# A change to a kernel

A Trainium2 kernel in raw Bass for eight cores. Each change is traced through the code before it is run; then its result is given, and at the end why.

## The inputs

From the reference program:

~~~python
D_MODEL = 2048
BATCH = 1
SEQ = 16384
DEPTH = 1
DEC_BATCH = 4
DEC_SEQ = 2048
PAST_LEN = 128
ATTN_WIDTH = D_MODEL // 2
HEAD_DIM = 64
N_HEADS = ATTN_WIDTH // HEAD_DIM
POOL_WIDTH = D_MODEL - ATTN_WIDTH
POOL_WINDOWS = (2, 4, 8, 16)
N_POOL_GROUPS = len(POOL_WINDOWS)
POOL_GROUP = POOL_WIDTH // N_POOL_GROUPS
DILATED_PATTERNS = ((128, 1), (512, 4), (2048, 16))
D_FF = 4 * D_MODEL
IN_WIDTH = 3 * ATTN_WIDTH + POOL_WIDTH
EPS = 1e-6
NEG = -1e30
kernel_name = "hybrid_dilated_attn_multiscale_pool_encoder"
def setup_inputs(seed: int = 0) -> dict:
    key = jax.random.key(seed)
    ks = jax.random.split(key, 11)
    f32 = jnp.float32
    x_prompt = jax.random.normal(ks[0], (BATCH, SEQ, D_MODEL), f32)
    x_sample = jax.random.normal(ks[1], (DEC_BATCH, DEC_SEQ, D_MODEL), f32)
    ln1_g = 1.0 + 0.02 * jax.random.normal(ks[2], (DEPTH, D_MODEL), f32)
    w_in = jax.random.normal(ks[3], (DEPTH, D_MODEL, IN_WIDTH), f32) * D_MODEL ** -0.5
    pool_w = jax.random.normal(ks[4], (DEPTH, N_POOL_GROUPS, POOL_GROUP, POOL_GROUP), f32) * POOL_GROUP ** -0.5
    pool_scale = 1.0 + 0.1 * jax.random.normal(ks[5], (DEPTH, POOL_WIDTH), f32)
    w_out = jax.random.normal(ks[6], (DEPTH, D_MODEL, D_MODEL), f32) * D_MODEL ** -0.5
    ln2_g = 1.0 + 0.02 * jax.random.normal(ks[7], (DEPTH, D_MODEL), f32)
    w1 = jax.random.normal(ks[8], (DEPTH, D_MODEL, D_FF), f32) * D_MODEL ** -0.5
    w2 = jax.random.normal(ks[9], (DEPTH, D_FF, D_MODEL), f32) * D_FF ** -0.5
    final_g = 1.0 + 0.02 * jax.random.normal(ks[10], (D_MODEL,), f32)
    return {"x_prompt": x_prompt, "x_sample": x_sample, "ln1_g": ln1_g, "w_in": w_in,
            "pool_w": pool_w, "pool_scale": pool_scale, "w_out": w_out, "ln2_g": ln2_g,
            "w1": w1, "w2": w2, "final_g": final_g}
~~~

## The kernel

This version passes the check below. Parts that the changes do not touch are left out, as marked.

~~~python
import contextlib
import numpy as np
import concourse.bass as bass
import concourse.mybir as mybir
from concourse.bass_utils import run_bass_kernel_spmd
F32 = mybir.dt.float32
BF16 = mybir.dt.bfloat16
U8 = mybir.dt.uint8
AF = mybir.ActivationFunctionType
ALU = mybir.AluOpType
D = 2048
DFF = 8192
EPS = 1e-6
NCORES = 8
KB = 1024
NREG = 7168
SEQ = [2, 3, 4, 5, 6, 7, 0, 1, 8, 9]
UNIT_ROW = (0, 1024, 4096)
HOME = {0: 0, 1: 1024, 2: 2048, 3: 5120, 4: 6144}
ROW_R2, ROW_L3 = 3072, 4096
NSTEP = 96
NSTEPS = 3 * NSTEP
LAG = 3
NPAIR = 24
KINDS = (16, 1, 4)
def step_of(i):
    u, r = divmod(i, NSTEP)
    hp, st = divmod(r, 12)
    return u, hp, st, KINDS[st % 3], st // 3
WEIGHT = {"K": 8, "Q": 8, "V": 8, "U": 8, "OP": 8, "F1": 8, "F2": 8, "MX": 2, "UH": 2, "S2": 2, "SF": 2}
# ... lines 31 to 34 left out
    for ev in dense:
# ... lines 36 to 45 left out
    def keys(s, following):
        for m in range(8):
            evs.extend([("K", s, m, 0), ("K", s, m, 1)])
            if m == 3:
                evs.extend([("S", s), ("R", s)])
                if s == 9:
                    evs.append(("SH",))
            if m % 2 == 1 and following and (s or m in (3, 5)):
                evs.append(("X", s + 1, m // 2 if s else (m + 1) // 2))
    def values(s, following):
        for j in range(4):
            for n in range(2):
                evs.extend([("V", s, j, n, 0), ("V", s, j, n, 1)])
            if following:
                evs.append(("X", s + 1, j))
    def queries(u):
        for m in range(8):
            for half in range(2):
                evs.extend([("Q", u, m, half, 0), ("Q", u, m, half, 1)])
# ... lines 65 to 79 left out
def stage_pooling():
    evs, pool = [("UH", m) for m in range(8)], []
    for G in range(12):
        u, g = divmod(G, 4)
        tiles = [(0, 0), (1, 0), (0, 1), (1, 1)] if u and not g else [(0, 0), (0, 1), (1, 0), (1, 1)]
        for n, (mm, half) in enumerate(tiles):
            while pool and pool[0][1] <= 2 * G + mm - 2:
                evs.append(pool.pop(0))
            for p in range(2):
                evs.append(("U", u, 2 * g + mm, half, p))
                if pool:
                    evs.append(pool.pop(0))
            mixing = ("MX", G - 2, 1, n) if n < 2 else ("MX", G - 1, 0, n - 2)
            if mixing[1] >= 0:
                while any(po[1] <= 2 * mixing[1] + 1 for po in pool):
# ... lines 95 to 101 left out
def stage_unit(u):
    a, last = [], None
    for m in range(16):
        for half in range(2):
            a.append(("OP", u, m, half, 0))
            if last:
                a.append(("SQ1", u) + last)
            a.append(("OP", u, m, half, 1))
            last = (m, half)
            if u == 0 and m in (2, 3):
                a.append(("MX", 11, m - 2, half))
    a.append(("SQ1", u) + last)
    fn = [("FN", u - 1, m, half) for m in range(16) for half in range(2)] if u else []
    for hf in range(2):
        for f in range(32):
            for half in range(2):
                a += [("F1", u, 32 * hf + f, half, 0), ("F1", u, 32 * hf + f, half, 1)]
                if fn and f >= 8 and not hf:
                    a.append(fn.pop(0))
            if not hf and f == 5:
                a += [("S2", u, 0), ("S2", u, 1)]
        last = None
        for m in range(16):
            for half in range(2):
                for p in range(4):
                    a.append(("F2", u, hf, m, half, p))
                    if p == 1 and hf and last:
                        a.append(("SQ2", u) + last)
                last = (m, half)
        if hf:
            a += [("SQ2", u) + last, ("SF", u, 0), ("SF", u, 1)]
    return a
PRE = 4
def program_order():
    p1 = stage_projection()
    pb, pool = stage_pooling()
    out = p1 + pb[:16] + spread(pb[16:], 0, NSTEP, 4)
    at = NSTEP
    for k in range(PRE):
        out.append(("AT", at + k))
        if k < 2:
            out.append(("MX", 10, 1, k))
        out += pool[2 * k:2 * k + 2]
    out += pool[2 * PRE:]
    at += PRE
    for u in range(3):
        d = stage_unit(u)
        end = (u + 2) * NSTEP + LAG if u < 2 else at
        if end > at:
            out += spread(d[:-50], at, end, 2) + d[-50:]
            at = end
        else:
            out += d
    return out, len(p1)
ORDER, P1_LEN = program_order()
SPLIT = {"K": 2, "Q": 2, "V": 2, "U": 2, "OP": 2, "F1": 2, "F2": 4}
ON_ACT = ("V", "S", "R", "SH", "MX", "F1", "S2", "SF")
ON_DVE = ("K", "Q", "UH", "U", "OP", "F2")
def group_of(ev):
    return ev[:-1] if ev[0] in SPLIT else ev
def count_groups():
    no, bk, before, evicted = {}, {}, {}, {}
    turn = {}
    n = {"act": 0, "dve": 0}
    for pos, ev in enumerate(ORDER):
        if ev[0] not in ON_ACT and ev[0] not in ON_DVE:
            continue
        g = group_of(ev)
        if g not in no:
            no[g] = len(no)
            bk[g] = no[g] % 8 if pos < P1_LEN else 6 + no[g] % 2
            before[g] = turn.get(bk[g])
            e = "act" if ev[0] in ON_ACT else "dve"
            n[e] += 1
            evicted[g] = (e, n[e])
            turn[bk[g]] = evicted[g]
        if pos < P1_LEN:
            end1 = (len(no), dict(n))
    return no, bk, before, evicted, end1
NO, BANK, BEFORE, EVICTED, END1 = count_groups()
def count_x():
    uses = {}
    for pos, ev in enumerate(ORDER):
        g = group_of(ev)
        if ev[0] in ("OP", "F2", "FN") and g not in uses:
            uses[g] = len(uses)
    return uses
NXB = 5
XUSE = count_x()
def count_w():
    tiles, first, last = {}, {}, {}
    for pos, ev in enumerate(ORDER):
        keys = []
        if ev[0] == "OP":
            keys = [("WO", ev[1], ev[2])]
        elif ev[0] == "F1":
            keys = [("W1", ev[1], ev[2])]
        elif ev[0] == "F2":
            keys = [("W2", ev[1], ev[2], ev[3], c) for c in range(2)]
        for k in keys:
            if k not in tiles:
                tiles[k] = len(tiles)
            last[tiles[k]] = NO[group_of(ev)] + 1
    return tiles, last
NWR = 6
WNO, WLAST = count_w()
WLIST = list(WNO)
def k_stores(s):
    return sum(2 if t in (4, 5) else 1 for t in range(s))
def v_copies(s, j):
    per = (0, 0, 1, 1, 1, 1, 2, 2, 0, 0)
    return sum(4 * per[t] for t in range(s)) + per[s] * j
def sums_of(t):
    return 8 * (t // 8) + max(t % 8, 1)
def v_stores(vt):
    return sum(1 for t in range(vt % 2, vt, 2) if t // 4 not in (6, 7))
class Engine:
    def __init__(self, e):
        self.e, self.seen = e, {}
    def wait_ge(self, s, v):
        if v > 0 and self.seen.get(s.name, 0) < v:
            self.seen[s.name] = v
            self.e.wait_ge(s, v)
def build_program():
    nc = bass.Bass("TRN2", target_bir_lowering=False)
    def din(name, shape, dt=F32):
        return nc.dram_tensor(name, list(shape), dt, kind="ExternalInput").ap()
    def dsc(name, shape, dt):
        return nc.dram_tensor(name, list(shape), dt).ap()
# ... lines 231 to 244 left out
    y = nc.dram_tensor("y", [3, 16, 2, 128, 512], F32, kind="ExternalOutput").ap()
    KT = dsc("KT", [8, 128, NREG], BF16)
    VA = dsc("VA", [NREG, 2048], BF16)
    QT = dsc("QT", [3, 8, 128, 1024], BF16)
    HB = dsc("HB", [6, 128, 8192], BF16)
    RRD = dsc("RRD", [6, 128, 512], F32)
    CAT = dsc("CAT", [3, 16, 128, 1024], BF16)
    X1D = dsc("X1D", [3, 16, 2, 128, 512], F32)
    X2D = dsc("X2D", [3, 16, 2, 128, 512], F32)
    WTB = dsc("WTB", [8, 128, 1536], BF16)
    stack = contextlib.ExitStack()
    TOP = 206 * KB + 512
    arena = stack.enter_context(nc.sbuf_tensor("arena", [128, TOP], U8))
    def view(off, shape, dt):
        n = 1
        for v in shape[1:]:
            n *= v
        nbytes = n * (4 if dt == F32 else 2)
        assert off % 4 == 0 and off + nbytes <= TOP, (off, nbytes)
        ap = arena[:, off:off + nbytes].bitcast(dt)
        if len(shape) == 3:
            ap = ap.rearrange("p (a b) -> p a b", b=shape[2])
        elif len(shape) == 4:
            ap = ap.rearrange("p (a b c) -> p a b c", b=shape[2], c=shape[3])
        return ap
    def small(name, shape, dt=F32):
        return stack.enter_context(nc.sbuf_tensor(name, shape, dt))
    def sem(name):
        return stack.enter_context(nc.semaphore(name))
    def sems(name, n):
        return [sem("%s%d" % (name, k)) for k in range(n)]
    g1, g2, gf = small("g1_sb", [128, 16]), small("g2_sb", [128, 16]), small("gf_sb", [128, 16])
    psc, vx, mab = small("psc_sb", [128, 8]), small("vx_sb", [128, 40]), small("mab_sb", [128, 2])
# ... lines 278 to 281 left out
    ps = stack.enter_context(nc.psum_tensor("ps", [128, 4096], F32))
    def bank(b):
        return ps[:, 512 * b:512 * b + 512]
    WQ = view(0, [128, 8, 16, 128], BF16)
# ... lines 286 to 289 left out
    WK = view(64 * KB, [128, 8, 16, 128], BF16)
# ... lines 291 to 296 left out
    WV = view(148 * KB, [128, 2, 16, 512], BF16)
# ... lines 298 to 300 left out
    WU = view(0, [128, 8, 16, 128], BF16)
    hU = [view(32 * KB + 16 * KB * k, [128, 16, 512], BF16) for k in range(3)]
    UTW = 1040
    ut = [view(80 * KB + 4160 * k, [128, UTW], F32) for k in range(2)]
    sa = view(80 * KB + 8320, [128, UTW], F32)
    xh = view(96 * KB, [128, 16, 48], F32)
# ... lines 307 to 313 left out
    mxs = [view(138 * KB + 2 * KB * k, [128, 1024], BF16) for k in range(2)]
    rrU = [view((134, 142)[k] * KB, [128, 2, 512], F32) for k in range(2)]
    uh = view(93 * KB, [128, 8, 48], F32)
    R = [view(32 * KB * k, [128, 16, 1024], BF16) for k in range(3)]
# ... lines 318 to 331 left out
    wt = [view(o + 3 * KB * k, [128, 1536], BF16) for k in range(2)]; o += 6 * KB
    NPT = 4
    pt = [view(o + 2 * KB * k, [128, 1024], BF16) for k in range(NPT)]; o += 2 * KB * NPT
    rc = view(o, [128, 1024], F32); o += 4 * KB
    aost = view(o, [128, 1024], BF16); o += 2 * KB
    assert o <= TOP, o
    def xk(m, half):
        n = 2 * m + half
        base = 32 * KB * ((2 + 2) % 3) if n < 16 else 150 * KB
        return view(base + 2 * KB * (n % 16), [128, 512], F32)
    c_ld = sems("c_ld", 6)
    c_one = sem("c_one")
    c_wtb = sem("c_wtb")
    wk_ld, wq_ld, wu_ld = sems("wk_ld", 8), sems("wq_ld", 8), sem("wu_ld")
    wv_ld = sems("wv_ld", 2)
    x_ld = sems("x_ld", 2)
    sq_rdy, h_rdy, acc_op = sem("sq_rdy"), sem("h_rdy"), sem("acc_op")
    dn = sem("dn")
    ev_act, ev_dve = sem("ev_act"), sem("ev_dve")
    ln_rdy = sem("ln_rdy")
    rr_rdy, rv_rdy = sem("rr_rdy"), sem("rv_rdy")
    k_st, kd_rdy, kd_st = sem("k_st"), sem("kd_rdy"), sems("kd_st", 2)
    ka_st, va_st = sems("ka_st", 2), sem("va_st")
    q_st = sems("q_st", 4)
    v1_rdy, v_st, vd_rdy, vd_st = sem("v1_rdy"), sems("v_st", 2), sem("vd_rdy"), sems("vd_st", 2)
    hb_st, rr_st = sems("hb_st", 2), sems("rr_st", 2)
    xh_ld, sqh_rdy, acch_op, hh_rdy, rh_rdy = [sem(n) for n in ("xh_ld", "sqh_rdy", "acch_op", "hh_rdy", "rh_rdy")]
    hu_ld, ru_ld = sems("hu_ld", 3), sems("ru_ld", 2)
    ed_ld = sem("ed_ld")
    pw_ld = sem("pw_ld")
    uh_cp, pl_d, pl_p = sem("uh_cp"), sem("pl_d"), sem("pl_p")
    mx_st = sems("mx_st", 2)
    k_ld, q_ld, wt_ld = sems("k_ld", 2), sems("q_ld", 2), sems("wt_ld", 2)
    v1_ld, v4_ld, v16_ld = sems("v1_ld", 4), sems("v4_ld", 4), sems("v16_ld", 2)
    sc_full, ex_rdy, pr_rdy, pv_done = [sem(n) for n in ("sc_full", "ex_rdy", "pr_rdy", "pv_done")]
    rc_rdy, o_rdy = sem("rc_rdy"), sem("o_rdy")
    ao_st = sem("ao_st")
    z_set = sem("z_set")
    cat_ld = sems("cat_ld", 4)
    w_ld = sems("w_ld", NWR)
    xb_ld, xb_st = sems("xb_ld", NXB), sems("xb_st", NXB)
    s2_rdy, h2_rdy = sem("s2_rdy"), sem("h2_rdy")
    as_op, r2_rdy = sem("as_op"), sem("r2_rdy")
    a_rdy = sem("a_rdy")
    xa_rdy = sem("xa_rdy")
    sf_rdy, af_op, rf_rdy = sem("sf_rdy"), sem("af_op"), sem("rf_rdy")
    y_rdy, yk_st = sem("y_rdy"), sem("yk_st")
    def evicted(q, g):
        e, n = EVICTED[g]
        q.wait_ge(ev_act if e == "act" else ev_dve, n)
    def end_of_projection(q):
        q.wait_ge(dn, END1[0])
        q.wait_ge(ev_act, END1[1]["act"])
        q.wait_ge(ev_dve, END1[1]["dve"])
    def free_h(s):
        if s in (2, 4):
            return NO["Q", s // 2, 7, 1] + 1
        return NO["V", s, 3, 1] + 1
    XST, per_slot = {}, [0] * NXB
    for g, k in XUSE.items():
        if not (g[0] == "F2" and g[1] == 2 and g[2] == 1):
            per_slot[k % NXB] += 1
        XST[k] = per_slot[k % NXB]
    XLIST, XLAST = list(XUSE), per_slot
    F2NO = {}
    for g in XUSE:
        if g[0] == "F2":
            F2NO[g] = len(F2NO)
    OPNO = {}
    for g in XUSE:
        if g[0] == "OP":
            OPNO[g] = len(OPNO)
    F1NO = {}
    for g in NO:
        if g[0] == "F1":
            F1NO[g] = len(F1NO)
    FNNO = {}
    for g in XUSE:
        if g[0] == "FN":
            FNNO[g] = len(FNNO)
    SQNO, SQFREE = {}, []
    nas = naf = 0
    for g in XUSE:
        if g[0] == "OP" and g[2] > 0:
            nas += 1
            SQNO[g] = len(SQFREE)
            SQFREE.append((0, nas))
        elif g[0] == "F2" and g[2] == 1 and g[3] > 0:
            naf += 1
            SQNO[g] = len(SQFREE)
            SQFREE.append((1, naf))
    def sq_free(q, n):
        if n >= 2:
            which, count = SQFREE[n - 2]
            q.wait_ge(af_op if which else as_op, count)
    def aT(u, f, half):
        f %= 32
        reg = R[u % 3] if f < 16 else R[(u + 1) % 3]
        return reg[:, f % 16, 512 * half:512 * half + 512]
    def acc_bank(hl, c2):
        return bank(2 + 2 * hl + c2)
    def score_ops(i):
        u, hp, st, d, part = step_of(i)
        K, Q = kt[hp % 2], qt[hp % 2]
        Q16 = Q.rearrange("p h (c i) -> p h c i", i=64)
        ops = []
        if d == 1:
            for v in (2 * part, 2 * part + 1):
                S = bank(v % 2).rearrange("p (h c i) -> p h c i", h=2, i=16)
# ... lines 441 to 445 left out
        elif d == 4:
            c = part
            Qr = Q[:, :, (c % 2) * 512:(c % 2) * 512 + 512].rearrange("p h (r w i) -> p w h r i", w=2, i=64)[:, c // 2]
            def keys(k):
                b = 768 + 512 * k + c
                return K[:, b:b + 509:4]
            S = bank(0).rearrange("p (h r i) -> p h r i", h=2, i=64)
            ops.append((keys(2), Qr[:, :, :, 32:64], S[:, :, :, 0:32]))
            ops.append((keys(0), Qr[:, :, :, 0:32], S[:, :, :, 32:64]))
            ops.append((keys(1), Qr, bank(1).rearrange("p (h r i) -> p h r i", h=2, i=64)))
        else:
            for ci in range(4):
                c = 2 * part + ci % 2 + 8 * (ci // 2)
                q0 = (c % 2) * 512 + (c // 2) * 64
                ops.append((K[:, c:c + 2033:16], Q[:, :, q0:q0 + 64],
                            bank(0)[:, 128 * ci:128 * ci + 128].rearrange("p (h i) -> p h i", h=2)))
            for c2 in range(2):
                c = 2 * part + c2
                two = Q16.rearrange("p h (b a c) i -> p h b a c i", b=2, a=2)[:, :, c2, :, part, :]
                ops.append((K[:, 2048 + c:2048 + c + 1017:8], two,
                            bank(1)[:, 256 * c2:256 * c2 + 256].rearrange("p (h a i) -> p h a i", h=2, a=2)))
        return ops
    def value_ops(i):
        u, hp, st, d, part = step_of(i)
        P = pt[i % NPT]
# ... lines 471 to 504 left out
    def pe_program(e):
# ... lines 506 to 524 left out
        def score(i):
            u, hp, st, d, part = step_of(i)
            n = i // 12
            if i == 0:
                end_of_projection(q)
            q.wait_ge(ex_rdy, i)
            if st == 0:
                q.wait_ge(k_ld[n % 2], 16 * (n // 2 + 1))
                q.wait_ge(q_ld[n % 2], 32 * (n // 2 + 1))
            for keys, queries, out in score_ops(i):
                ins = e.matmul(out, lhsT=keys, rhs=queries, start=True, stop=True, skip_group_check=True)
            ins.then_inc(sc_full, 1)
        def open_bank(g):
            if BEFORE[g] is not None:
                eng, n = BEFORE[g]
                q.wait_ge(ev_act if eng == "act" else ev_dve, n)
            return bank(BANK[g])
        q.wait_ge(c_one, 2)
        for ev in ORDER:
# ... lines 544 to 602 left out
            elif kind == "MX":
                G, dtl, half = ev[1:4]
                q.wait_ge(pw_ld, 16)
                q.wait_ge(pl_p, 2 * G + 2)
                for cc in range(2):
                    ins = e.matmul(out, lhsT=pw[:, G % 4, cc, 128 * dtl:128 * dtl + 128],
# ... lines 609 to 620 left out
            elif kind == "F1":
# ... lines 622 to 624 left out
                for kc in range(8 * part, 8 * part + 8):
                    if f == 0:
                        q.wait_ge(h2_rdy, OPNO["OP", u, kc, half] + 1)
                    ins = e.matmul(out, lhsT=wr[t % NWR][:, kc, :],
                                   rhs=R[(u + 2) % 3][:, kc, 512 * half:512 * half + 512],
# ... lines 630 to 634 left out
            elif kind == "F2":
# ... lines 636 to 639 left out
                for k in range(8 * part, 8 * part + 8):
                    if m == 0:
                        q.wait_ge(a_rdy, F1NO["F1", u, 32 * hf + k, half] + 1)
                    ins = e.matmul(out, lhsT=wr[t % NWR][:, k % 16, :], rhs=aT(u, k, half),
                                   start=(k == 0), stop=(k == 31))
            elif kind == "SF":
                u, half = ev[1:3]
                q.wait_ge(af_op, 30 * (u + 1))
# ... lines 648 to 650 left out
    def act_program(e):
        q = Engine(e)
        def reciprocals(n):
            q.wait_ge(pv_done, 12 * n + 12)
            for hl in range(2):
                if n:
                    q.wait_ge(o_rdy, 2 * (n - 1) + hl + 1)
                r = rc[64 * hl:64 * hl + 64, :]
                e.activation(out=r, in_=ps[64:128, 1024 + 1024 * hl:2048 + 1024 * hl],
                             func=AF.Ln).then_inc(ln_rdy, 1)
                q.wait_ge(ln_rdy, 2 * n + hl + 1)
                e.activation(out=r, in_=r, func=AF.Exp, scale=-1.0).then_inc(rc_rdy, 1)
        q.wait_ge(c_one, 3)
        for ev in ORDER:
# ... lines 665 to 668 left out
            if kind == "X":
                n = 4 * ev[1] + ev[2]
                q.wait_ge(x_ld[n % 2], 16 * (n // 2 + 1))
                for k in range(2):
                    t = 2 * n + k
                    if t >= 2:
                        q.wait_ge(acc_op, sums_of(t - 2))
                    e.activation(out=sqx[k], in_=xc[n % 2][:, 2 * k:2 * k + 2, :], func=AF.Square).then_inc(sq_rdy, 1)
            elif kind == "XH":
                q.wait_ge(xh_ld, 16)
                e.activation(out=sqh, in_=xh, func=AF.Square).then_inc(sqh_rdy, 1)
            elif kind == "AT":
                i = ev[1]
                if i < NSTEPS:
                    q.wait_ge(sc_full, i + 1)
                    if i >= NPT:
                        q.wait_ge(pv_done, i - NPT + 1)
                    e.activation(out=pt[i % NPT], in_=ps[:, 0:1024], func=AF.Exp,
                                 scale=0.125).then_inc(ex_rdy, 1)
                if i >= LAG and (i - LAG) % 12 == 11:
                    reciprocals((i - LAG) // 12)
            elif kind == "S":
                q.wait_ge(dn, NO[g] + 1)
                e.activation(out=lnrow, in_=bank(BANK[g]), func=AF.Ln, scale=1.0 / D,
                             bias=epsc[0:128, 0:1]).then_inc(ev_act, 1)
            elif kind == "R":
                s = ev[1]
                q.wait_ge(dn, NO[g] + 1)
                e.activation(out=lnr, in_=bank(BANK[g])[:, 0:4], func=AF.Ln, scale=1.0 / D,
                             bias=epsc[0:128, 0:1]).then_inc(ev_act, 1)
                evicted(q, ("S", s))
                if s >= 2:
                    evicted(q, ("Q", s // 2 - 1, 7, 1) if s - 2 < 6 else ("K", s - 2, 7))
                    if s - 2 < 6:
                        q.wait_ge(rr_st[s % 2], 16 * ((s - 2) // 2 + 1))
                e.activation(out=rrow[s % 2], in_=lnrow, func=AF.Exp, scale=-0.5).then_inc(rr_rdy, 1)
                evicted(q, g)
                e.activation(out=rv[:, 4 * s:4 * s + 4], in_=lnr, func=AF.Exp, scale=-0.5).then_inc(rv_rdy, 1)
            elif kind == "V":
                s, j, n = ev[1:4]
                vt = 4 * s + j
                q.wait_ge(dn, NO[g] + 1)
                if n == 0:
                    q.wait_ge(k_st, 16 * 2)
                    q.wait_ge(rv_rdy, s + 1)
                    q.wait_ge(v_st[vt % 2], 16 * v_stores(vt))
                    if vt >= 2:
                        q.wait_ge(vd_rdy, v_copies((vt - 1) // 4, (vt - 1) % 4))
                e.activation(out=vst[vt % 2][:, 8 * n:8 * n + 8, 0:64],
                             in_=bank(BANK[g]).rearrange("p (a b) -> p a b", b=64), func=AF.Copy,
                             scale=rv[:, vt:vt + 1]).then_inc(ev_act, 1)
            elif kind == "SH":
                q.wait_ge(dn, NO[g] + 1)
                e.activation(out=acch, in_=bank(BANK[g])[:, 0:48], func=AF.Ln, scale=1.0 / D,
                             bias=epsc[0:128, 0:1]).then_inc(ev_act, 1)
                evicted(q, g)
                e.activation(out=rh, in_=acch, func=AF.Exp, scale=-0.5).then_inc(rh_rdy, 1)
            elif kind == "MX":
                G, dtl, half = ev[1:4]
                mo = 2 * G + dtl
                q.wait_ge(dn, NO[g] + 1)
                if half == 0:
                    end_of_projection(q)
                    q.wait_ge(c_ld[3], 16)
                    q.wait_ge(mx_st[mo % 2], 16 * (mo // 2))
                e.activation(out=mxs[mo % 2][:, 512 * half:512 * half + 512], in_=bank(BANK[g]), func=AF.Copy,
                             scale=psc[:, mo % 8:mo % 8 + 1]).then_inc(ev_act, 1)
            elif kind == "SQ1":
                u, m, half = ev[1:4]
                g = ("OP", u, m, half)
                x = xb[XUSE[g] % NXB]
                evicted(q, g)
                if m == 0:
                    q.wait_ge(c_ld[1], 16)
                    if u:
                        evicted(q, ("F2", u - 1, 1, 15, 1))
                    e.activation(out=accs[half], in_=x, func=AF.Square).then_inc(s2_rdy, 1)
                else:
                    n = SQNO[g]
                    sq_free(q, n)
                    e.activation(out=sq[n % 2], in_=x, func=AF.Square).then_inc(s2_rdy, 1)
                if u == 0 and m == 8:
                    q.wait_ge(pl_p, 24)
                e.activation(out=R[(u + 2) % 3][:, m, 512 * half:512 * half + 512], in_=x, func=AF.Copy,
                             scale=g2[:, m:m + 1]).then_inc(h2_rdy, 1)
                e.dma_start(out=X1D[u, m, half], in_=x).then_inc(xb_st[XUSE[g] % NXB], 16)
            elif kind == "SQ2":
                u, m, half = ev[1:4]
                g = ("F2", u, 1, m, half)
                x = xk(m, half) if u == 2 else xb[XUSE[g] % NXB]
                q.wait_ge(xa_rdy, F2NO[g] + 1)
                if m == 0:
                    q.wait_ge(y_rdy, 32 * u)
                    e.activation(out=accf[half], in_=x, func=AF.Square).then_inc(sf_rdy, 1)
                else:
                    n = SQNO[g]
                    sq_free(q, n)
                    e.activation(out=sq[n % 2], in_=x, func=AF.Square).then_inc(sf_rdy, 1)
                if u < 2:
                    e.dma_start(out=X2D[u, m, half], in_=x).then_inc(xb_st[XUSE[g] % NXB], 16)
            elif kind == "F1":
                n = F1NO[g]
                q.wait_ge(dn, NO[g] + 1)
                if n >= 2:
                    q.wait_ge(a_rdy, n - 1)
                else:
                    q.wait_ge(mx_st[0], 16 * 12)
                    q.wait_ge(mx_st[1], 16 * 12)
                e.activation(out=rl[n % 2], in_=bank(BANK[g]), func=AF.Relu).then_inc(ev_act, 1)
            elif kind in ("S2", "SF"):
                u, half = ev[1:3]
                buf = accs[half] if kind == "S2" else accf[half]
                q.wait_ge(dn, NO[g] + 1)
                e.activation(out=buf, in_=bank(BANK[g]), func=AF.Ln, scale=1.0 / D,
                             bias=epsc[0:128, 0:1]).then_inc(ev_act, 1)
                evicted(q, g)
                if kind == "S2":
                    e.activation(out=buf, in_=buf, func=AF.Exp, scale=-1.0).then_inc(r2_rdy, 1)
                else:
                    e.activation(out=buf, in_=buf, func=AF.Exp, scale=-0.5).then_inc(rf_rdy, 1)
    def dve_program(e):
        q = Engine(e)
        adds = 0
        def normalise(n):
            if n:
                q.wait_ge(ao_st, 16 * n)
            for hl in range(2):
                q.wait_ge(rc_rdy, 2 * n + hl + 1)
                o = aost[64 * hl:64 * hl + 64, :].rearrange("p (i c b) -> p i c b", c=8, b=2)
                acc_hl = ps[0:64, 1024 + 1024 * hl:2048 + 1024 * hl]
                r = rc[64 * hl:64 * hl + 64, :]
                e.tensor_tensor(out=o, in0=acc_hl.rearrange("p (b c i) -> p i c b", b=2, i=64),
                                in1=r.rearrange("p (b c i) -> p i c b", b=2, i=64), op=ALU.mult).then_inc(o_rdy, 1)
        q.wait_ge(c_ld[0], 16)
        for ev in ORDER:
# ... lines 804 to 807 left out
            if kind == "X":
# ... lines 809 to 815 left out
                for k in range(4):
                    ins = e.tensor_scalar(out=hh_p[s % 2][:, 4 * c + k, :], in0=xc[n % 2][:, k, :],
                                          scalar1=g1[:, 4 * c + k:4 * c + k + 1], scalar2=None, op0=ALU.mult)
                ins.then_inc(h_rdy, 1)
                for k in range(2):
# ... lines 821 to 831 left out
            elif kind == "K":
# ... lines 833 to 835 left out
                if m == 0 and s >= 2:
                    q.wait_ge(k_st, 16 * k_stores(s))
                e.tensor_tensor(out=kst[s][:, m, :], in0=bank(BANK[g]), in1=rrow[s % 2], op=ALU.mult).then_inc(ev_dve, 1)
                if m % 2 and s in (2, 3, 6, 7):
                    n = 4 * (s - 2 if s < 4 else s - 4) + m // 2
                    q.wait_ge(kd_st[n % 2], 16 * min(n // 2, 4))
                    q.wait_ge(ka_st[n % 2], 16 * (n // 2 - 4))
                    q.wait_ge(c_ld[5], 16)
                    evicted(q, g)
                    col = 0 if s < 4 else 1
                    e.tensor_scalar(out=kdup[n % 2], in0=kst[s][:, m - 1:m + 1, :], scalar1=mab[:, col:col + 1],
                                    scalar2=None, op0=ALU.mult).then_inc(kd_rdy, 1)
            elif kind == "Q":
                u, m, half = ev[1:4]
# ... lines 850 to 854 left out
                o = qst[n % 4].rearrange("p (b c i) -> p b c i", c=8, i=64)[:, :, :, 32 * half:32 * half + 32]
                e.tensor_tensor(out=o, in0=bank(BANK[g]).rearrange("p (i c b) -> p b c i", c=8, b=2),
                                in1=rrow[half].rearrange("p (i c b) -> p b c i", c=8, b=2),
                                op=ALU.mult).then_inc(ev_dve, 1)
            elif kind == "V" and ev[3] == 0:
                vt = 4 * ev[1] + ev[2]
# ... lines 861 to 866 left out
                e.tensor_scalar(out=vst[vt % 2][:, :, 64:128], in0=ones_b[:].unsqueeze(1).to_broadcast([128, 16, 64]),
                                scalar1=vx[:, vt:vt + 1], scalar2=None, op0=ALU.mult).then_inc(v1_rdy, 1)
            elif kind == "V":
                s, j = ev[1:3]
                vt = 4 * s + j
                copies = v_copies(s, j + 1) - v_copies(s, j)
                if copies:
                    evicted(q, g)
                    q.wait_ge(v1_rdy, vt + 1)
                for k in range(copies):
                    n = v_copies(s, j) + k
                    if n % 2 == 0:
                        q.wait_ge(vd_st[0], 16 * (n // 2))
                    else:
                        q.wait_ge(vd_st[1], 16 * min(n // 2, 8))
                        q.wait_ge(va_st, 16 * (n // 2 - 8))
                    e.tensor_scalar(out=vdup[n % 2], in0=vst[vt % 2].rearrange("p a b -> p (a b)"),
                                    scalar1=mab[:, k:k + 1], scalar2=None, op0=ALU.mult).then_inc(vd_rdy, 1)
            elif kind == "XH":
                q.wait_ge(xh_ld, 16)
                for kc in range(16):
                    ins = e.tensor_scalar(out=hh[:, kc, :], in0=xh[:, kc, :], scalar1=g1[:, kc:kc + 1],
                                          scalar2=None, op0=ALU.mult)
                ins.then_inc(hh_rdy, 1)
            elif kind == "UH":
                q.wait_ge(dn, NO[g] + 1)
                q.wait_ge(rh_rdy, 1)
                e.tensor_tensor(out=uh[:, ev[1], :], in0=bank(BANK[g])[:, 0:48], in1=rh,
                                op=ALU.mult).then_inc(ev_dve, 1)
            elif kind == "U":
                u, m, half = ev[1:4]
                n = 8 * u + m
                t = ut[n % 2]
                q.wait_ge(dn, NO[g] + 1)
                q.wait_ge(ru_ld[u % 2], 16 * (u // 2 + 1))
                if half == 0 and n >= 2:
                    q.wait_ge(pl_p, n - 1)
                e.tensor_tensor(out=t[:, 8 + 512 * half:520 + 512 * half], in0=bank(BANK[g]), in1=rrU[u % 2][:, half, :],
                                op=ALU.mult).then_inc(ev_dve, 1)
                if half == 0:
                    evicted(q, ("UH", m))
                    e.tensor_copy(out=t[:, 0:8], in_=uh[:, m, 16 * u:16 * u + 8]).then_inc(uh_cp, 1)
                    e.tensor_copy(out=t[:, 1032:1040], in_=uh[:, m, 16 * u + 8:16 * u + 16]).then_inc(uh_cp, 1)
            elif kind == "PO":
                n, lvl = ev[1:3]
                u, m = divmod(n, 8)
                t, G, w = ut[n % 2], n // 2, 2 << (m // 2)
                if lvl == 0:
                    q.wait_ge(uh_cp, 2 * n + 2)
                    evicted(q, ("U", u, m, 1))
                    q.wait_ge(pl_p, n)
                else:
                    q.wait_ge(pl_d, adds)
                if lvl <= m // 2:
                    src = sa if lvl else t
                    wide = UTW + 1 - (2 << lvl)
                    e.tensor_tensor(out=sa[:, 0:wide], in0=src[:, 0:wide], in1=src[:, 1 << lvl:wide + (1 << lvl)],
                                    op=ALU.add).then_inc(pl_d, 1)
                    adds += 1
                else:
                    q.wait_ge(ed_ld, 16)
                    mean = sa[:, 8 - w // 2:1032 - w // 2]
                    for k, cols in enumerate((mean[:, 0:8], mean[:, 1016:1024])):
                        e.tensor_tensor(out=cols, in0=cols, in1=edge[:, G, 8 * k:8 * k + 8], op=ALU.mult).then_inc(pl_d, 1)
                        adds += 1
                    q.wait_ge(pl_d, adds)
                    if n >= 4:
                        q.wait_ge(dn, NO["MX", (n - 4) // 2, 1, 1] + 1)
                    e.scalar_tensor_tensor(out=pooled[n % 4], in0=mean, scalar=1.0 / w, in1=t[:, 8:1032],
                                           op0=ALU.mult, op1=ALU.subtract).then_inc(pl_p, 1)
            elif kind == "AT":
                i = ev[1]
                if i < NSTEPS:
                    u, hp, st, d, part = step_of(i)
                    n = i // 12
                    q.wait_ge(wt_ld[n % 2], 16 * (n // 2 + 1))
                    q.wait_ge(ex_rdy, i + 1)
                    p = pt[i % NPT].rearrange("p (a b c) -> p a b c", a=2, c=512 if d < 16 else 256)
                    if d == 16:
                        w = wt[n % 2][:, 1024:1536].rearrange("p (a c) -> p a c", a=2).unsqueeze(2)
                        w = w.to_broadcast([128, 2, 2, 256])
                    else:
                        lo = 0 if d == 1 else 512
                        w = wt[n % 2][:, lo:lo + 512].unsqueeze(1).to_broadcast([128, 2, 512])
                        p = p[:, :, 0, :]
                    e.tensor_tensor(out=p, in0=p, in1=w, op=ALU.mult).then_inc(pr_rdy, 1)
                if i >= LAG and (i - LAG) % 12 == 11:
                    normalise((i - LAG) // 12)
            elif kind == "OP":
                k = XUSE[g]
                q.wait_ge(dn, NO[g] + 1)
                q.wait_ge(xb_ld[k % NXB], 16 * (k // NXB + 1))
                e.tensor_tensor(out=xb[k % NXB], in0=bank(BANK[g]), in1=xb[k % NXB], op=ALU.add).then_inc(ev_dve, 1)
            elif kind == "F2":
                u, hf, m, half = ev[1:5]
                n = F2NO[g]
                q.wait_ge(dn, NO[g] + 1)
                q.wait_ge(r2_rdy, 2 * u + half + 1)
                if n >= 2:
                    q.wait_ge(xa_rdy, n - 1)
                e.tensor_tensor(out=tt[n % 2], in0=bank(BANK[g]), in1=accs[half], op=ALU.mult).then_inc(ev_dve, 1)
            elif kind == "FN":
                u, m, half = ev[1:4]
# ... lines 970 to 973 left out
                e.scalar_tensor_tensor(out=xb[k % NXB], in0=xb[k % NXB], scalar=gf[:, m:m + 1], in1=accf[half],
                                       op0=ALU.mult, op1=ALU.mult).then_inc(y_rdy, 1)
        q.wait_ge(xa_rdy, len(F2NO))
        q.wait_ge(sf_rdy, 96)
        for m in range(16):
            for half in range(2):
                q.wait_ge(rf_rdy, 5 + half)
                x = xk(m, half)
                e.scalar_tensor_tensor(out=x, in0=x, scalar=gf[:, m:m + 1], in1=accf[half],
                                       op0=ALU.mult, op1=ALU.mult).then_inc(y_rdy, 1)
    def pool_program(e):
        q = Engine(e)
        tiles = 0
        def weight_tile(t):
            if t >= NWR:
                q.wait_ge(dn, WLAST[t - NWR])
            key = WLIST[t]
            if key[0] == "WO":
                src = wo_d[key[2]]
            elif key[0] == "W1":
                src = w1_d[key[2]]
            else:
                src = w2_d[key[2], key[3], key[4]]
            e.dma_start(out=wr[t % NWR], in_=src.rearrange("p (a b) -> p a b", b=128)).then_inc(w_ld[t % NWR], 16)
        def add_keys(n):
            s, k = n // 4 + 4, n % 4
            q.wait_ge(kd_rdy, n + 1)
            q.wait_ge(kd_st[0], 16 * 4)
            q.wait_ge(kd_st[1], 16 * 4)
            r = ROW_L3 + 512 * (s - 6)
            e.dma_start(out=KT[2 * k:2 * k + 2, :, r:r + 512].rearrange("m p r -> p m r"), in_=kdup[n % 2],
                        accum_op=ALU.add).then_inc(ka_st[n % 2], 16)
        def add_values(vt):
            s, j = vt // 4, vt % 4
            n = v_copies(s, j) + 1
            q.wait_ge(vd_rdy, n + 1)
            q.wait_ge(vd_st[0], 16 * 4)
            q.wait_ge(vd_st[1], 16 * 4)
            r = ROW_L3 + 512 * (s - 6) + 128 * j
            e.dma_start(out=VA[r:r + 128, :], in_=vdup[n % 2], accum_op=ALU.add).then_inc(va_st, 16)
# ... lines 1014 to 1020 left out
        for ev in ORDER:
# ... lines 1022 to 1070 left out
            elif kind == "SQ1" and ev[2] > 0:
                u, m, half = ev[1:4]
                g = ("OP", u, m, half)
                n = 30 * u + 2 * (m - 1) + half
                q.wait_ge(s2_rdy, OPNO[g] + 1)
                q.wait_ge(as_op, n - 1)
                e.tensor_tensor(out=accs[half], in0=accs[half], in1=sq[SQNO[g] % 2], op=ALU.add).then_inc(as_op, 1)
            elif kind == "SQ2" and ev[2] > 0:
# ... lines 1079 to 1081 left out
                q.wait_ge(af_op, n - 1)
                e.tensor_tensor(out=accf[half], in0=accf[half], in1=sq[SQNO["F2", u, 1, m, half] % 2],
                                op=ALU.add).then_inc(af_op, 1)
            elif kind == "F1" and whole:
                u, f, half = ev[1:4]
                n = F1NO[g]
                evicted(q, g)
                if f == 0 and half == 0:
                    q.wait_ge(dn, NO["U", 2, 7, 1] + 1)
                if f % 32 == 0 and (u or f):
                    before = ("F2", u, 0, 15, 1) if f else ("F2", u - 1, 1, 15, 1)
                    q.wait_ge(dn, NO[before] + 1)
                if f % 32 == 16:
                    q.wait_ge(dn, NO["OP", u, 15, 1] + 1)
                e.tensor_tensor(out=aT(u, f, half), in0=rl[n % 2], in1=rl[n % 2], op=ALU.mult).then_inc(a_rdy, 1)
            elif kind == "F2" and whole:
                u, hf, m, half = ev[1:5]
                k, n = XUSE[g], F2NO[g]
                evicted(q, g)
                q.wait_ge(xb_ld[k % NXB], 16 * (k // NXB + 1))
                o = xb[k % NXB]
                if u == 2 and hf == 1:
                    o = xk(m, half)
                    q.wait_ge(pv_done, NSTEPS)
                    q.wait_ge(ao_st, 16 * 24)
                    q.wait_ge(dn, NO["F1", 2, 63, 1] + 1)
                e.tensor_tensor(out=o, in0=xb[k % NXB], in1=tt[n % 2], op=ALU.add).then_inc(xa_rdy, 1)
            while whole and g in NO and tiles >= NWR and tiles < len(WLIST) and WLAST[tiles - NWR] <= NO[g] + 1:
                weight_tile(tiles)
                tiles += 1
    def sp_program(e):
        q = Engine(e)
        def x_chunk(n):
            if n >= 2:
                q.wait_ge(h_rdy, n - 1)
                q.wait_ge(sq_rdy, 2 * (n - 1))
            if n == 4:
                q.wait_ge(wk_ld[4], 16)
            c = n % 4
            e.dma_start(out=xc[n % 2], in_=xt_d[n // 4][:, 4 * c:4 * c + 4, :]).then_inc(x_ld[n % 2], 16)
        def store_keys(s):
            evicted(q, ("K", s, 7))
            rows = [HOME[SEQ[s] // 2] + 512 * (s % 2)]
            if s in (4, 5):
                rows.append(ROW_R2 + 512 * (s % 2))
            for r in rows:
                e.dma_start(out=KT[:, :, r:r + 512].rearrange("m p r -> p m r"), in_=kst[s]).then_inc(k_st, 16)
        def store_masked_keys(n):
            k, r = n % 4, ROW_L3 + 512 * (n // 4)
            q.wait_ge(kd_rdy, n + 1)
            e.dma_start(out=KT[2 * k:2 * k + 2, :, r:r + 512].rearrange("m p r -> p m r"),
                        in_=kdup[n % 2]).then_inc(kd_st[n % 2], 16)
        def store_values(vt):
            s, j = vt // 4, vt % 4
            evicted(q, ("V", s, j, 1))
            q.wait_ge(v1_rdy, vt + 1)
            if s not in (6, 7):
                r = HOME[SEQ[s] // 2] + 512 * (s % 2) + 128 * j
                e.dma_start(out=VA[r:r + 128, :],
                            in_=vst[vt % 2].rearrange("p a b -> p (a b)")).then_inc(v_st[vt % 2], 16)
            if 2 <= s < 8:
                n = v_copies(s, j)
                r = (0, ROW_L3, ROW_R2, 0)[s // 2] + 512 * (s % 2) + 128 * j
                q.wait_ge(vd_rdy, n + 1)
                e.dma_start(out=VA[r:r + 128, :], in_=vdup[n % 2]).then_inc(vd_st[n % 2], 16)
        def store_queries(n):
            q.wait_ge(ev_dve, EVICTED["Q", n // 8, n % 8, 1][1])
            e.dma_start(out=QT[n // 8, n % 8], in_=qst[n % 4]).then_inc(q_st[n % 4], 16)
        def load_h(t):
            if t >= 3:
                q.wait_ge(dn, NO["U", (t - 3) // 2, 7, (t - 3) % 2] + 1)
            q.wait_ge(hb_st[t % 2], 16 * 3)
            e.dma_start(out=hU[t % 3], in_=HB[t].rearrange("p (a b) -> p a b", b=512)).then_inc(hu_ld[t % 3], 16)
        def load_rows(u):
            if u == 2:
                evicted(q, ("U", 0, 7, 1))
            q.wait_ge(rr_st[0], 16 * 3)
            q.wait_ge(rr_st[1], 16 * 3)
            e.dma_start(out=rrU[u % 2], in_=RRD[2 * u:2 * u + 2].rearrange("a p t -> p a t")).then_inc(ru_ld[u % 2], 16)
        def store_mixed(mo):
            evicted(q, ("MX", mo // 2, mo % 2, 1))
            e.dma_start(out=CAT[mo // 8, 8 + mo % 8], in_=mxs[mo % 2]).then_inc(mx_st[mo % 2], 16)
        def load_pair(n):
            u, hp = divmod(n, 8)
            R0 = UNIT_ROW[u]
            if n >= 2:
                q.wait_ge(sc_full, 12 * (n - 1))
                q.wait_ge(pr_rdy, 12 * (n - 1))
            e.dma_start(out=kt[n % 2], in_=KT[hp, :, R0:R0 + 3072]).then_inc(k_ld[n % 2], 16)
            q.wait_ge(z_set, 2)
            for hl in range(2):
                r = slice(64 * hl, 64 * hl + 64)
                e.dma_start(out=qt[n % 2][r, hl, :], in_=QT[u, hp, r, :]).then_inc(q_ld[n % 2], 16)
            e.dma_start(out=wt[n % 2], in_=WTB[hp]).then_inc(wt_ld[n % 2], 16)
        def load_v1(n, part):
            u, hp = divmod(n, 8)
            if n:
                q.wait_ge(pv_done, 12 * (n - 1) + 3 * part + 2)
            b = UNIT_ROW[u] + 960 + 256 * part
            vc = slice(256 * hp, 256 * hp + 256)
            e.dma_start(out=v1[:, 2 * part:2 * part + 2, :],
                        in_=VA[b:b + 256, vc].rearrange("(v p) c -> p v c", p=128)).then_inc(v1_ld[part], 16)
            if part == 0:
                e.dma_start(out=v1[:, 8, :], in_=VA[b + 1024:b + 1152, vc]).then_inc(v1_ld[0], 16)
        def load_v4(n, part):
            u, hp = divmod(n, 8)
            if n:
                q.wait_ge(pv_done, 12 * (n - 1) + 3 * part + 3)
            b = UNIT_ROW[u] + 768
            vc = slice(256 * hp, 256 * hp + 256)
            e.dma_start(out=v4[:, part], in_=VA[b:b + 1536, vc].rearrange("(k p r) c -> r p k c", p=128, r=4)[part]
                        ).then_inc(v4_ld[part], 16)
# ... lines 1194 to 1207 left out
        def store_heads(n):
            q.wait_ge(o_rdy, 2 * n + 2)
            e.dma_start(out=CAT[n // 8, n % 8], in_=aost).then_inc(ao_st, 16)
        def load_cat(u, quarter):
            if u:
                q.wait_ge(dn, NO["F1", u - 1, 63, 1] + 1)
            elif quarter < 2:
                q.wait_ge(dn, NO["U", 2, 7, 0] + 1)
# ... lines 1216 to 1226 left out
        def load_x(k):
            if k >= len(XLIST):
                return
            g = XLIST[k]
            if k >= NXB:
                b = XLIST[k - NXB]
                if b[0] == "F2" and b[1] == 2 and b[2] == 1:
                    q.wait_ge(xa_rdy, F2NO[b] + 1)
                else:
                    q.wait_ge(xb_st[k % NXB], 16 * XST[k - NXB])
                if b[0] == "OP":
                    q.wait_ge(h2_rdy, OPNO[b] + 1)
                elif b[0] == "F2" and b[2] == 1 and b[1] < 2:
                    q.wait_ge(sf_rdy, 32 * b[1] + 2 * b[3] + b[4] + 1)
            if g[0] == "OP":
                u, m, half = g[1:4]
                src = xt_d[2 * u + half][:, m, :]
# ... lines 1244 to 1254 left out
        def store_x(k):
            g = XLIST[k]
            if g[0] == "OP" or g[0] == "F2" and g[2] == 1:
                return
            elif g[0] == "F2":
                q.wait_ge(xa_rdy, F2NO[g] + 1)
                dst = X1D[g[1], g[3], g[4]]
            else:
                q.wait_ge(y_rdy, FNNO[g] + 1)
                dst = y[g[1], g[2], g[3]]
            e.dma_start(out=dst, in_=xb[k % NXB]).then_inc(xb_st[k % NXB], 16)
# ... lines 1266 to 1274 left out
        for ev in ORDER:
# ... lines 1276 to 1373 left out
            elif kind == "MX" and ev[3] == 1:
# ... lines 1375 to 1377 left out
                if mixed == 22:
                    q.wait_ge(dn, NO["MX", 10, 1, 1] + 1)
                    for k in range(3):
                        load_x(k)
# ... lines 1382 to 1437 left out
        def _(e):
            pe_program(e)
        @block.scalar
        def _(e):
            act_program(e)
        @block.vector
        def _(e):
            dve_program(e)
        @block.gpsimd
        def _(e):
            pool_program(e)
        @block.sync
        def _(e):
            sp_program(e)
# ... lines 1452 to 1475 left out
def _edge(pos, T):
    out = np.zeros((4, len(pos)), dtype=np.float32)
    for g, w in enumerate((2, 4, 8, 16)):
        out[g] = w / (np.clip(pos + w // 2, 0, T) - np.clip(pos - w // 2, 0, T)).astype(np.float32)
    return out
def _rows(x, lo, hi):
    T = x.shape[0]
    out, ok = np.zeros((hi - lo, D), dtype=np.float32), np.zeros(hi - lo, dtype=np.float32)
    a, b = max(lo, 0), min(hi, T)
    if b > a:
        out[a - lo:b - lo] = x[a:b]
        ok[a - lo:b - lo] = 1.0
    return out, ok
_NC_CACHE = {}
# ... lines 1490 to 1496 left out
    def by_columns(w):
        n = w.shape[1] // 128
        return f(w.reshape(16, 128, n, 128).transpose(2, 1, 0, 3).reshape(n, 128, 2048))
    def channels(v, n):
        return f(f(v).reshape(n, 128).T)
# ... lines 1502 to 1555 left out
~~~

## The check

Each version is built for the chip and then run in the instruction-level simulator with its race detector on. The run must end, and the outputs must be finite and agree with the reference within bounds. A version can fail by a data race, a semaphore race, a deadlock, NaN or inf, wrong values, a read of memory that it has not written, or a refusal by the build. The simulator fills memory that was never written with NaN and refuses most reads of bytes that still belong to an earlier tile. The race detector takes semaphore waits and drains, with what follows from them, as order. Queue order serves between TensorE's matmuls and transposes, except in the row-tile case below; on another engine it does not order a compute instruction's write after an earlier compute instruction's read, whatever the distance. It also counts as data races, when nothing orders them, two engines on one PSUM bank and 32-partition quadrant, reads included; two matmuls from different row tiles of one tiling mode into one bank and quadrant; and two Pool instructions in which different Q7 cores both read or both write the same 16 partitions, the cores being counted from each operand's start partition. A wait on an engine's compute instruction covers its earlier compute instructions. Most reads of SBUF or PSUM bytes last written under another tensor's name are refused, padding included.

## Change 1, to the kernel above

~~~diff
--- before.py
+++ after.py
@@ -155,8 +155,8 @@
     return out, len(p1)
 ORDER, P1_LEN = program_order()
 SPLIT = {"K": 2, "Q": 2, "V": 2, "U": 2, "OP": 2, "F1": 2, "F2": 4}
-ON_ACT = ("V", "S", "R", "SH", "MX", "F1", "S2", "SF")
-ON_DVE = ("K", "Q", "UH", "U", "OP", "F2")
+ON_ACT = ("V", "S", "R", "SH", "U", "MX", "F1", "S2", "SF")
+ON_DVE = ("K", "Q", "UH", "OP", "F2")
 def group_of(ev):
     return ev[:-1] if ev[0] in SPLIT else ev
 def count_groups():
@@ -359,7 +359,7 @@
     hu_ld, ru_ld = sems("hu_ld", 3), sems("ru_ld", 2)
     ed_ld = sem("ed_ld")
     pw_ld = sem("pw_ld")
-    uh_cp, pl_d, pl_p = sem("uh_cp"), sem("pl_d"), sem("pl_p")
+    uh_cp, us_rdy, pl_d, pl_p = sem("uh_cp"), sem("us_rdy"), sem("pl_d"), sem("pl_p")
     mx_st = sems("mx_st", 2)
     k_ld, q_ld, wt_ld = sems("k_ld", 2), sems("q_ld", 2), sems("wt_ld", 2)
     v1_ld, v4_ld, v16_ld = sems("v1_ld", 4), sems("v4_ld", 4), sems("v16_ld", 2)
@@ -401,6 +401,10 @@
     for g in XUSE:
         if g[0] == "OP":
             OPNO[g] = len(OPNO)
+    UNO = {}
+    for g in NO:
+        if g[0] == "U":
+            UNO[g] = len(UNO)
     F1NO = {}
     for g in NO:
         if g[0] == "F1":
@@ -723,6 +727,16 @@
                              bias=epsc[0:128, 0:1]).then_inc(ev_act, 1)
                 evicted(q, g)
                 e.activation(out=rh, in_=acch, func=AF.Exp, scale=-0.5).then_inc(rh_rdy, 1)
+            elif kind == "U":
+                u, m, half = ev[1:4]
+                n = 8 * u + m
+                q.wait_ge(dn, NO[g] + 1)
+                if half == 0:
+                    end_of_projection(q)
+                    if n >= 2:
+                        q.wait_ge(pl_p, n - 1)
+                e.activation(out=ut[n % 2][:, 8 + 512 * half:520 + 512 * half], in_=bank(BANK[g]),
+                             func=AF.Copy).then_inc(ev_act, 1)
             elif kind == "MX":
                 G, dtl, half = ev[1:4]
                 mo = 2 * G + dtl
@@ -897,14 +911,14 @@
                 u, m, half = ev[1:4]
                 n = 8 * u + m
                 t = ut[n % 2]
-                q.wait_ge(dn, NO[g] + 1)
+                evicted(q, g)
                 q.wait_ge(ru_ld[u % 2], 16 * (u // 2 + 1))
-                if half == 0 and n >= 2:
-                    q.wait_ge(pl_p, n - 1)
-                e.tensor_tensor(out=t[:, 8 + 512 * half:520 + 512 * half], in0=bank(BANK[g]), in1=rrU[u % 2][:, half, :],
-                                op=ALU.mult).then_inc(ev_dve, 1)
+                cols = t[:, 8 + 512 * half:520 + 512 * half]
+                e.tensor_tensor(out=cols, in0=cols, in1=rrU[u % 2][:, half, :], op=ALU.mult).then_inc(us_rdy, 1)
                 if half == 0:
                     evicted(q, ("UH", m))
+                    if n >= 2:
+                        q.wait_ge(pl_p, n - 1)
                     e.tensor_copy(out=t[:, 0:8], in_=uh[:, m, 16 * u:16 * u + 8]).then_inc(uh_cp, 1)
                     e.tensor_copy(out=t[:, 1032:1040], in_=uh[:, m, 16 * u + 8:16 * u + 16]).then_inc(uh_cp, 1)
             elif kind == "PO":
@@ -913,7 +927,7 @@
                 t, G, w = ut[n % 2], n // 2, 2 << (m // 2)
                 if lvl == 0:
                     q.wait_ge(uh_cp, 2 * n + 2)
-                    evicted(q, ("U", u, m, 1))
+                    q.wait_ge(us_rdy, UNO["U", u, m, 1] + 1)
                     q.wait_ge(pl_p, n)
                 else:
                     q.wait_ge(pl_d, adds)
@@ -1154,7 +1168,7 @@
             e.dma_start(out=hU[t % 3], in_=HB[t].rearrange("p (a b) -> p a b", b=512)).then_inc(hu_ld[t % 3], 16)
         def load_rows(u):
             if u == 2:
-                evicted(q, ("U", 0, 7, 1))
+                q.wait_ge(us_rdy, 16)
             q.wait_ge(rr_st[0], 16 * 3)
             q.wait_ge(rr_st[1], 16 * 3)
             e.dma_start(out=rrU[u % 2], in_=RRD[2 * u:2 * u + 2].rearrange("a p t -> p a t")).then_inc(ru_ld[u % 2], 16)
~~~

### Trace

1. The hunks, in order.
- `ON_ACT`/`ON_DVE`: the "U" groups move to the act side, so `EVICTED`, `BEFORE` and later counts on `ev_act`/`ev_dve` are renumbered.
- A new semaphore `us_rdy`.
- `UNO`: numbers the U groups in `NO` order.
- act_program gains a "U" branch: PSUM bank to `ut[n % 2]` by Copy, `ev_act` +1, with waits on `dn`, `end_of_projection` and `pl_p`.
- dve "U": waits for the ACT copy, multiplies in place by `rrU`, increments `us_rdy`; the `pl_p` wait moves to just before the edge copies.
- PO level 0: waits on `us_rdy` in place of the eviction.
- `load_rows(2)`: waits `us_rdy` 16 in place of the eviction.

2. Renumbering. `count_groups` fixes `n[e]` at the first part of a group, while the increment comes at the last part. Could another ACT group start between the two parts of a U? The loop is `for p in range(2): evs.append(("U", ..., p))` with only `pool.pop(0)` between, and PO events belong to no group. `mixing` is computed after that loop, although the lines that append it are left out. The `AT` events that `spread` inserts have no group either. The OP/MX pairs in `stage_unit` put MX after part 1. The table and the issue order agree on the printed lines.

3. Which part triggers the branch? The head of the ACT loop is left out. F1 and V are split kinds already handled there with one increment each, and their branches contain no part test, so the filter acts before the branch. U has `SPLIT` 2 and the same shape.

4. PSUM. U in the pooling stage sits in bank `6 + no % 2`. The ACT copy waits `q.wait_ge(dn, NO[g] + 1)`, so both matmul parts are finished. The next group on that bank calls `open_bank`, which takes `BEFORE[g]`, now ("act", count), and waits on `ev_act`. DVE no longer touches the bank for U. MX and U alternate, so with an even start U keeps one parity and MX the other. The Exp at AT reads columns 0:1024, banks 0 and 1, and the normalise and reciprocal reads are in banks 2 to 5. No two engines meet on a bank.

5. Operands. ACT reads fp32 PSUM and writes fp32 SBUF, 512 columns, which the Trainium skill's PSUM page allows to ScalarE. The in-place DVE multiply has two SBUF inputs, both starting at partition 0, thus one quadrant; source and destination are the same pattern. The value is bank × rrU as before, with a Copy to fp32 between.

6. First writes into `ut`. `ut` lies at 80 KB to 88.1 KB, inside `WK` (64 to 96 KB). Does ACT overwrite weights still in use? `end_of_projection(q)` at half 0 waits `dn` for `END1[0]`, `ev_act` and `ev_dve`, and the K matmuls precede P1_LEN. The `WK` loads precede those matmuls. `END1` is taken before any U, so the ACT wait on its own `ev_act` names increments already issued. Half 1 follows in the same stream of waits.

7. Reuse of `ut`. For n = 2, half 0, ACT waits `pl_p` 1, meaning PO of n = 0 has written `pooled` and read `t[:, 8:1032]`; its level-0 read is earlier on DVE and covered. For n = 9 the wait is 8, covering PO 7 on `ut[1]`. For n = 23 it is 22, covering PO 21. Half 1 has no such wait, but half 0 of the same n comes earlier on ACT in both tile orders, (0,0),(0,1),(1,0),(1,1) and (0,0),(1,0),(0,1),(1,1).

8. The DVE multiply. It waits `evicted(q, g)`, now an `ev_act` count, so it reads what ACT wrote. Its write over the bytes that PO n-2 read is ordered through `pl_p` → ACT → `ev_act`. The ACT write of half 1 is to columns 520:1032, the half-0 multiply to 8:520, the edge copies to 0:8 and 1032:1040: disjoint.

9. Edge copies. The old `pl_p` wait stood ahead of the multiply; did moving it expose anything? `q.wait_ge(pl_p, n - 1)` stands directly before both `tensor_copy` calls, and PO n-2 reads columns 0:1040 at level 0. Closed for all n ≥ 2; n = 0 and 1 have no predecessor.

10. PO level 0. `us_rdy` is incremented only by DVE, once per U group in ORDER. `UNO` goes by `NO`, the same order. For the reordered group u = 1, m = 0: UNO values are (0,0) = 16, (1,0) = 17, (0,1) = 18, (1,1) = 19. PO of m = 0 waits 19 increments, covering both halves of m = 0. `uh_cp` 2n+2 counts half-0 events in n order: for n = 8, 18, after nine half-0 events. The VectorE page of the Trainium skill warns that a same-engine read after write needs a semaphore; this wait supplies it.

11. `load_rows(2)`. Unit 0 has 8 × 2 = 16 U groups, and they come first, so `us_rdy` 16 means every read of `rrU[0]` by unit 0 is finished. Waiting for the eviction would now name only the ACT copy; the replacement names the multiply. The unit-2 multiplies wait `ru_ld[0]` 32.

12. Deadlock. ACT now blocks on DVE: U of n needs PO n-2. `while pool and pool[0][1] <= 2 * G + mm - 2` emits those before U in ORDER, so DVE reaches them without passing this U. PO waits for MX `(n - 4) // 2` on `dn`; the old kernel held DVE at this same U behind the same POs. The multiply needs the ACT copy at the same position. ACT events ahead of it (AT, MX) need PE, SP and DVE work from earlier events; MX(2,0,0) just before U(0,7,1) needs `mx_st[0]` 32, the stores of mo 0 and 2, issued at earlier MX events. The call of `load_rows(2)` is in left-out lines, so its place on SP is not judged. No cycle appears.

13. Later users of the 80 KB range. `R[2]` slabs from m = 8 start at 80 KB; SQ1 waits `pl_p` 24 there. That covers all POs, hence all multiplies, edge copies and, through them, the ACT copies into `ut`. Waits on `dn` for U in the pool and load programs concern matmul reads and keep their meaning.

14. Semaphore races. `us_rdy` and `pl_p` have DVE as sole source, `ev_act` has ACT; nothing is cleared. The named semaphores stay below the 256 on the core, of which some are reserved.

15. Weighing. No fault was found. The riskiest new access is the ACT write into `ut[n % 2]` against DVE's PO reads two tiles back, closed by `q.wait_ge(pl_p, n - 1)`; next is the `rrU[0]` reload, closed by `us_rdy` 16. The remaining doubt is in the left-out loop heads and SP placement. The forecast is a pass.

Verdict before the run: it passes the check (chance of passing: 90 in 100).

### Result

The version passed the check. It also gave the right result on a Trainium2 chip.

## Why change 1 passed

A near version failed with a data race:

~~~text
RaceCondition: Single-core race (core 0)
READ(arena) without proper synchronization with prior op WRITE(arena) which is DVE instruction #598, but this READ is only synchronized with DVE instructions through #597.
Prior Instruction I-29776 : DVE TensorTensor out=[dt.float32@arena_set+21000:[[52864, 128], [1, 512]]] in=[dt.float32@arena_set+21000:[[52864, 128], [1, 512]], dt.float32@arena_set+36864:[[52864, 128], [1, 512]]] op=AluOpType.mult  update:S[us_rdy]++1
[cut]
~~~

From that version to this one:

~~~diff
--- before.py
+++ after.py
@@ -402,4 +402,8 @@
         if g[0] == "OP":
             OPNO[g] = len(OPNO)
+    UNO = {}
+    for g in NO:
+        if g[0] == "U":
+            UNO[g] = len(UNO)
     F1NO = {}
     for g in NO:
@@ -924,5 +928,5 @@
                 if lvl == 0:
                     q.wait_ge(uh_cp, 2 * n + 2)
-                    q.wait_ge(us_rdy, 2 * n + 2)
+                    q.wait_ge(us_rdy, UNO["U", u, m, 1] + 1)
                     q.wait_ge(pl_p, n)
                 else:
~~~

The easiest place to break is the first pooling add on `ut[n % 2]`. It reads both halves of the tile, which DVE now multiplies in place just before, so it must wait for the half-1 multiply.

`stage_pooling` orders the tiles `(0, 0), (1, 0), (0, 1), (1, 1)` when `u and not g`. For u = 1, m = 0 (n = 8) the four multiplies are therefore `us_rdy` increments 17, 18, 19 and 20, and its half 1 is the 19th. `UNO["U", u, m, 1] + 1` gives 19.

The near version waited `2 * n + 2` = 18, which stops at half 0 of m = 1. Its message fits: `arena_set+21000` fp32 is byte 84000, column 520 of `ut[0]`. The other operand, 36864, is byte 147456, half 1 of `rrU[1]`. That is the half-1 multiply of a unit-1 tile with even n, and only n = 8 there has the short count. The unsynchronised read is likely the level-0 add; the message does not name it.

The deciding rule is the check's: on DVE, queue order alone does not order these accesses. The VectorE page of the Trainium skill agrees that a same-engine read after write needs a semaphore. The near version on the chip: not run.

The trace in hindsight. Step 10 decided it: it numbered the reordered group 16 to 19 and found the wait of 19, the point at which the near version fails.

Step 4 is false in "MX and U alternate, so with an even start U keeps one parity". For G = 0 no MX passes `if mixing[1] >= 0`, so its four U groups have consecutive numbers and take both bank 6 and bank 7; the first two of G = 1 also have no MX between. `open_bank` with `BEFORE[g]` still closes the bank question.

Steps 2, 3, 12 and 15 rested partly on left-out loop heads, `spread` and the place of `load_rows(2)`; the pass settles those doubts for this build.

To carry over. When a DVE result becomes an in-place step counted by its own semaphore, number the increments in issue order, including groups whose tiles are reordered, before trusting a closed formula such as `2 * n + 2`.
